# A change to a kernel

A Trainium2 kernel in raw Bass. Each change is traced through the code before it is run; then its result is given, and at the end why.

## The inputs

From the reference program:

~~~python
D_MODEL = 1024
BATCH = 1
SEQ = 512
DEPTH = 2
N_MIXERS = 2
N_HGRN_LAYERS = (DEPTH + 1) // 2
N_DSA_LAYERS = DEPTH // 2
HGRN_EXPAND = 128
HGRN_HEADS = D_MODEL // HGRN_EXPAND
HGRN_DK = HGRN_EXPAND
HGRN_DV = D_MODEL // HGRN_HEADS
HGRN_CHUNK = 32
ATT_HEADS = 16
ATT_HEAD_DIM = D_MODEL // ATT_HEADS
ATT_KV_HEADS = 2
ATT_GROUP = ATT_HEADS // ATT_KV_HEADS
IDX_HEADS = 8
IDX_HEAD_DIM = 64
TOPK_MAX = 256
Q_BLOCK = 128
DSA_SPLITS = (ATT_HEADS * ATT_HEAD_DIM, ATT_KV_HEADS * ATT_HEAD_DIM, ATT_KV_HEADS * ATT_HEAD_DIM,
              IDX_HEADS * IDX_HEAD_DIM, IDX_HEAD_DIM, IDX_HEADS)
DSA_IN_WIDTH = sum(DSA_SPLITS)
REL_BUCKETS = 32
REL_MAX_DIST = 128
D_FF = 2816
CONV_WIDTH = 3
EPS = 1e-6
NEG_BIG = -1e30
TINY = 1e-30
N_MIXERS_2 = 3
GRID_W = 64
N_HEADS = 16
HEAD_DIM = D_MODEL // N_HEADS
N_KV_HEADS = 4
ROPE_THETA = 10000.0
HY_ORDER = 2
HY_EMB_DIM = 33
HY_FILTER_WIDTH = 64
HY_FAST_DECAY = 0.3
HY_SLOW_DECAY = 1.5
HY_TARGET = 1e-2
S5_GROUP = 16
def setup_inputs(seed=0):
    out = dict(first_inputs(seed))
    for name, value in second_inputs(seed + 1).items():
        if name != "x":
            out[name + "_2"] = value
    return out
def setup_inputs(seed=0):
    import zlib
    import numpy as np
    out = dict(_drawn_inputs(seed))
    spreads = {}
    factors = {'rel_bias': 4.501,
     'ffn_conv_b': 3.834,
     'norm1_g_2': 4.652,
     'norm2_g_2': 6.547,
     'final_g_2': 2.957,
     'attn_q_gain_2': 8.0,
     'attn_k_gain_2': 8.0,
     'hy_conv_b_2': 4.749,
     'hy_f_b1_2': 4.105,
     'hy_f_b2_2': 3.017,
     'hy_f_freq_2': 8.0,
     'ffn_conv_b_2': 8.0}
    for name, (base, spread) in spreads.items():
        noise = np.random.default_rng([zlib.crc32(name.encode()), seed]).standard_normal(out[name].shape)
        drawn = base * np.exp(spread * noise) if base else spread * noise
        out[name] = __import__('jax').numpy.asarray(drawn.astype(out[name].dtype))
    for name, factor in factors.items():
        out[name] = (out[name] * factor).astype(out[name].dtype)
    return out
~~~

## The kernel

This version passes the check below. Parts that the changes do not touch are left out, as marked.

~~~python
import math
from contextlib import ExitStack
import numpy as np
import concourse.bass as bass
from concourse import mybir
F = mybir.dt.float32
R = mybir.dt.float32r
ALU = mybir.AluOpType
ACTF = mybir.ActivationFunctionType
AX_X = mybir.AxisListType.X
MUL, ADD, SUB = ALU.mult, ALU.add, ALU.subtract
L = 512
D = 1024
NT = D // 128
DFF = 2816
CW = 2048
NRAW, NW = 3, 3
# ... lines 18 to 27 left out
STAT, OB, HB = 7, 3, 7
# ... lines 29 to 50 left out
def _vec_layout():
    at = 0
    for name, n in (
        ("attn_norm", 16), ("ffn_norm", 16), ("final_norm", 8), ("gate_norm", 1), ("lower", 8),
# ... lines 55 to 62 left out
def shape_constants():
# ... lines 64 to 100 left out
    deltas = np.abs(np.linspace(math.log(1e-2) / 1.5, math.log(1e-2) / 0.3, D, dtype=f32))
    decay = np.exp(-tl[:, None] * deltas[None, :]).astype(f32)
    c["decay"] = decay[order].reshape(4, 128, D).transpose(1, 0, 2)
# ... lines 104 to 113 left out
    def then_inc(self, sem, by):
        return self
# ... lines 116 to 120 left out
    def wait_ge(self, sem, value):
        if self.e is not None and self.seen.get(sem, 0) < value:
            self.seen[sem] = value
            self.e.wait_ge(sem, value)
# ... lines 125 to 131 left out
    def activation(self):
        return self.e.activation if self.e else nothing
# ... lines 134 to 140 left out
    def tensor_tensor(self):
        return self.e.tensor_tensor if self.e else nothing
# ... lines 143 to 172 left out
class Signals:
# ... lines 174 to 176 left out
    def mark(self, name, *events, by=1):
        self.total[name] = self.total.get(name, 0) + by
        for event in events:
            self.value[event] = (name, self.total[name])
        self.newest[name.split("_")[0]] = (name, self.total[name])
        return (self.handles[name] if self.handles else None), by
    def end(self, engine, stage):
        self.value["end", stage, engine] = self.newest[engine]
    def at(self, *event):
        if self.counted is None:
            return None, 0
        name, value = self.counted[event]
        return self.handles[name], value
def stream_plan(A):
# ... lines 191 to 195 left out
        placed, at = [], 0
# ... lines 197 to 216 left out
    for j in range(4):
        w(("hgrn", "i", j), cols(hw, 2048 + 256 * j, 256))
    for j in range(4):
        w(("hgrn", "g", j), cols(hw, 3072 + 256 * j, 256))
    for h in range(8):
        w(("hgrn", "fq", h), cols(hw, 1024 + 128 * h, 128), cols(hw, 128 * h, 128))
    dense("hgrn", "out", A["hgrn_w_out"][0])
# ... lines 224 to 252 left out
    for it in items:
        late = it["i"] >= first_after
        it["r"], it["w"] = it["i"] % NRAW, (it["i"] + late) % NW
# ... lines 256 to 260 left out
def build(nc, A, out):
    ctx = ExitStack()
    with ctx:
# ... lines 264 to 267 left out
        ps = [ctx.enter_context(nc.psum_tensor(f"ps{b}", [128, 512], F)) for b in range(8)]
        x = sb([128, NT, L])
        hh, hl = sb([128, NT, L], R), sb([128, NT, L], R)
        raw = [sb([128, CW]) for _ in range(NRAW)]
        wh = [sb([128, CW], R) for _ in range(NW)]
        wl = [sb([128, CW], R) for _ in range(NW)]
        vec = sb([128, NVEC])
        ident, ones = sb([128, 128]), sb([128, 128])
        sq = [sb([128, L]) for _ in range(2)]
# ... lines 277 to 279 left out
        eps, warm = sb([128, 1]), sb([128, 1])
# ... lines 281 to 283 left out
        cact = sb([128, 8])
# ... lines 285 to 287 left out
        with ExitStack() as st:
            xt = sb([128, 4, D], stack=st)
            oh, relb, bv = sb([32, 640], stack=st), sb([32, 16], stack=st), sb([16, 640], stack=st)
        with ExitStack() as st:
            H = Memory()
            H.I = sb([128, 4, D], stack=st)
# ... lines 294 to 342 left out
        with ExitStack() as st:
            ot = sb([128, 4, D], stack=st)
        items = {it["key"]: it for it in stream_plan(A)}
        by_number = sorted(items.values(), key=lambda it: it["i"])
        def v(name, i=0, n=1):
            a, m = VEC[name]
            assert i + n <= m
            return vec[:, a + i:a + i + n]
# ... lines 351 to 354 left out
        hold = (fw["i"] + 2) % NW
# ... lines 356 to 368 left out
        Y.ef, Y.tv = [sq[0], sq[1]], [ht[0], ht[1]]
# ... lines 370 to 390 left out
        mark, at = signals.mark, signals.at
        def pe_program(pe):
            mark, at, end = signals.mark, signals.at, signals.end
            freed = [None] * 8
            def wait_bank(b):
                for event in freed[b] or ():
# ... lines 397 to 410 left out
            def project(sem, key, banks, done, then, tile=None, ready=None, rows=None):
# ... lines 412 to 419 left out
                for k in rows:
                    for event in ready(k):
                        pe.wait_ge(*at(*event))
                    for j, bk in enumerate(banks):
# ... lines 424 to 426 left out
                        if last:
                            m.then_inc(*mark(sem, done[j], *([("used", key)] if j == 1 else [])))
                            freed[bk] = then[j]
            def project_tokens(key, c0, n, o, tt, ready):
# ... lines 431 to 433 left out
                for k in range(NT):
                    for event in ready(k):
                        pe.wait_ge(*at(*event))
                    m = product(o, [((hh[:, k, c], hl[:, k, c]), (a[:, k, c0:c0 + n], b[:, k, c0:c0 + n]))], k == 0, k == NT - 1)
# ... lines 438 to 451 left out
            def normalise(stage, i):
                freed[STAT] = [("rms", stage)]
                spread(STAT, i, ("wide", stage), ("spread", stage))
                freed[STAT] = [("t", stage, 7)]
            def residual(sem, r, keys, banks, ready, tile=None, stats=True, gain=False):
# ... lines 457 to 460 left out
                if stats:
                    kinds = (0, 1) if gain else (0,)
                    for i in kinds:
                        if i == 0:
                            wait_bank(STAT)
                        pe.wait_ge(*at("sum", r, i, 5))
                        token_sums(STAT, rb[i], ones[:, 0:1], i == 0, False, to=4 * i)
                        pe.wait_ge(*at("sq", r, i, 6))
                        token_sums(STAT, (ht if i else sq)[0], ones[:, 0:1], False, False, to=4 * i).then_inc(
                            *mark("pe_stat", ("sq_used", r, i, 6)))
                    for i in kinds:
                        pe.wait_ge(*at("sq", r, i, 7))
                        token_sums(STAT, (ht if i else sq)[1], ones[:, 0:1], False, True, to=4 * i).then_inc(
                            *mark("pe_stat", ("sq_used", r, i, 7), *([("stat", r)] if i == kinds[-1] else [])))
            def begin():
                pe.wait_ge(*at("onehot"))
                pe.wait_ge(*at("rel_bias"))
                for i in range(2):
                    pe.matmul(ps[5 + i][0:16, 0:320], relb[:, :], oh[:, 320 * i:320 * i + 320], start=True, stop=True).then_inc(
                        *mark("pe_begin", ("bias_mm", i)))
                    freed[5 + i] = [("bias", i)]
                pe.wait_ge(*at("ones"))
                pe.wait_ge(*at("ident"))
                for j in range(NT + 2):
                    if j >= 2:
                        pe.wait_ge(*at("sq0", j - 2))
                        token_sums(STAT, sq[j % 2], ones[:, 0:1], j == 2, j == NT + 1).then_inc(
                            *mark("pe_begin", ("sq0_used", j - 2), *([("stat", 0)] if j == NT + 1 else [])))
                    if j >= NT:
                        continue
                    b = j % 4
                    wait_bank(b)
                    for t in range(4):
# ... lines 494 to 500 stand in the diff
                for c in range(4):
                    key = ("hgrn", "i", c)
                    a, b = w_views(items[key])
                    wait_weights(key)
                    for tt in range(4):
                        wait_bank(tt)
                    for k in range(NT):
                        for event in ready(k):
                            pe.wait_ge(*at(*event))
                        for tt in range(4):
                            t = slice(128 * tt, 128 * tt + 128)
                            m = product(ps[tt][:, 0:256], [((hh[:, k, t], hl[:, k, t]), (a[:, k, :], b[:, k, :]))], k == 0, k == NT - 1)
                            if k == NT - 1:
                                m.then_inc(*mark("pe_hgrn", ("i_mm", c, tt), *([("used", key)] if tt == 3 else [])))
                                freed[tt] = [("i", c, tt)]
                for c in range(4):
                    project("pe_hgrn", ("hgrn", "g", c), (0, 1) if c % 2 else (2, 3), [("g_mm", 2 * c + i) for i in range(2)],
                            [[("g", 2 * c + i)] for i in range(2)], ready=ready)
                def head(h, rows):
                    project("pe_hgrn", ("hgrn", "fq", h), (0, 1), [("f_mm", h), ("q_mm", h)], [[("k_raw", h)], [("q", h)]], ready=ready, rows=rows)
                def scores(h, n, bk):
                    wait_bank(bk)
                    i = h % 2
                    if n is None:
                        pe.wait_ge(*at("q", h))
                        pe.wait_ge(*at("k", h))
                        a_, b_ = H.K[i], H.Q[i]
                    else:
# ... lines 529 to 542 left out
                    freed[bk] = [("collect", h, n)]
                def values(h):
# ... lines 545 to 562 left out
                    freed[OB] = [("o", h)]
                def head_sums(h):
                    wait_bank(HB)
                    pe.wait_ge(*at("o2", h))
                    token_sums(HB, sq[h % 2], ones[:, 0:1], True, True).then_inc(*mark("pe_hgrn", ("o2_sum", h)))
                    freed[HB] = [("rms", "head", h)]
                def head_spread(h):
                    spread(HB, (h + 1) % 2, ("wide", "head", h), ("spread", "head", h))
                    freed[HB] = [("m", h)]
                head(0, None)
                n_level = 0
                for h in range(8):
                    for i, n in enumerate(ORDER):
                        if h < 7 and i < NT:
# ... lines 577 to 586 left out
                residual("pe_hgrn", 1, [("hgrn", "out", j) for j in range(4)], ((2, 3), (4, 5)),
                         lambda k: [("h", "mix", k, "hi"), ("h", "mix", k, "lo")])
                end("pe", "hgrn")
            def ffn(n):
# ... lines 591 to 609 left out
                def down(gi):
# ... lines 611 to 613 left out
                    residual(sem, r0 + gi, [(stage, "down", gi, j) for j in range(4)], ((0, 1), (4, 5)),
                             lambda k: [("a", n, t0 + k, "hi"), ("a", n, t0 + k, "lo")],
                             tile=lambda k: (N.ah[:, (t0 + k) % ACT_RING, :], N.al[:, (t0 + k) % ACT_RING, :]),
                             stats=last, gain=n == 1)
# ... lines 618 to 629 left out
                if n in ADA:
                    ada_finish(ADA[n][2])
                    freed[6] = [("mod", n)]
                end("pe", stage)
            def attend(units, logits, value, o_of, M, s_ready, o_done):
# ... lines 635 to 637 left out
                for i in range(n + lag + 1):
                    u = i - lag
                    if 0 <= u < n:
# ... lines 641 to 647 left out
                        freed[b] = [("pt", s_ready, u)]
                    if i < n:
# ... lines 650 to 652 left out
                        freed[b] = [("logits_read", s_ready, i)]
# ... lines 654 to 675 left out
            def dsa():
# ... lines 677 to 685 left out
                for k in range(NT):
                    for o, c in ((ps[4][:, :], slice(0, 128)), (ps[5][0:8, :], slice(128, 136))):
                        m = product(o, [((a[:, k, c], b[:, k, c]), (hh[:, k, :], hl[:, k, :]))], k == 0, k == NT - 1)
                        if k == NT - 1:
                            m.then_inc(*mark("pe_dsa", *([("ki_mm",)] if c.start == 0 else [("wi_mm",), ("used", key)])))
                freed[4] = [("ki",)]
# ... lines 692 to 696 left out
                freed[5] = [("wi",)]
# ... lines 698 to 701 left out
                for tt in range(1, 4):
                    keys = 128 * (tt + 1)
                    for h in range(8):
# ... lines 705 to 709 left out
                        freed[b] = [("relu", n)]
# ... lines 711 to 716 left out
                freed[2] = [("dv",)]
# ... lines 718 to 729 left out
                freed[5], freed[6] = ([("h", "dsa_o", j, "hi"), ("h", "dsa_o", j, "lo")] for j in (6, 7))
# ... lines 731 to 733 left out
            def end_and_modulated():
                freed[STAT] = [("r2",)]
                spread(STAT, 1, ("wide", "attn", 1), ("spread", "attn"))
                spread(6, 0, ("wide", "attn", 0), ("spread", "final"))
                freed[STAT] = [("t", "attn", 7)]
                freed[6] = [("x", 9, 7)]
            def attention():
                ready = lambda k: [("h", "attn", k, "hi"), ("h", "attn", k, "lo")]
                waiting = dict(middle=[], end=[])
                def rotate_middle(n):
# ... lines 744 to 748 left out
                    token_sums(b1, sq[n % 2], T.pairs[:, :], True, True).then_inc(*mark("pe_attn", ("rot_sum", n)))
                    freed[b1] = [("rms", "rot", n)]
# ... lines 751 to 753 left out
                    freed[b2] = [("rot_sin", n)]
                def rotate_end(n):
                    b1 = ((4, 5), (6, 7))[n % 2][0]
                    spread(b1, n % 2, ("wide", "rot", n), ("spread", "rot", n))
                    freed[b1] = [("rot", n)]
# ... lines 759 to 768 left out
                for tt in range(4):
# ... lines 770 to 773 left out
                    freed[b] = [("av", tt)]
# ... lines 775 to 790 left out
                freed[5], freed[6] = ([("h", "attn_o", j, "hi"), ("h", "attn_o", j, "lo")] for j in (6, 7))
# ... lines 792 to 794 left out
            def hyena():
                ready = lambda k: [("h", "hy", k, "hi"), ("h", "hy", k, "lo")]
                for c in range(12):
                    project("pe_hy", ("hy", "in", c), ((0, 1), (2, 3))[c % 2], [("u_mm", 2 * c + i) for i in range(2)],
                            [[("u", 2 * c + i)] for i in range(2)], ready=ready)
                    if c in (3, 6):
# ... lines 801 to 810 left out
                        freed[4] = [("a_read", c // 6)]
                fwh, fwl = w_views(fw)
                ivh, ivl = w_views(iv)
                def filters(i):
                    for lt in range(4):
# ... lines 816 to 821 left out
                        freed[b] = [("filter", i, lt)]
                def filter_norm(i):
# ... lines 824 to 829 left out
                    freed[7] = [("norm", i)]
                def transform(name, i, ft, srcs):
                    wait_weights(("hy", "fw"))
                    for half, b in enumerate(((4, 5), (0, 1))[ft]):
# ... lines 834 to 840 left out
                        freed[b] = [(name, i, ft, "even" if half == 0 else "all")]
# ... lines 842 to 845 left out
                def tokens(i):
                    cq = i % 4
                    for half in range(2):
# ... lines 849 to 857 left out
                        freed[b] = [("z", i, half, "lo")]
                def invert(i):
                    wait_weights(("hy", "iv"))
                    for ft in range(2):
                        pe.wait_ge(*at("y", i, ft, "hi"))
                        pe.wait_ge(*at("y", i, ft, "lo"))
                        for ct in range(2):
# ... lines 865 to 873 left out
                            if ft == 1:
                                m.then_inc(*mark("pe_hy", ("out_mm", i, ct), *([("used", ("hy", "iv"))] if i == 7 and ct == 1 else [])))
                                freed[b] = [("conv_read", i, ct)]
# ... lines 877 to 908 left out
            def finish():
                freed[STAT] = [("rms", "final2")]
                spread(STAT, 1, ("wide", "final2"), ("spread", "final2"))
                for tt in range(4):
                    for half in range(2):
# ... lines 914 to 920 left out
                        freed[b] = [("out", tt, half)]
            begin()
            end("pe", "begin")
            normalise("hgrn", 0)
            hgrn()
            normalise("ffn0", 1)
            ffn(0)
            normalise("dsa", 0)
            dsa()
            normalise("ffn1", 1)
# ... lines 931 to 933 left out
            normalise("ffn2", 0)
            ffn(2)
            normalise("hy", 1)
            hyena()
            normalise("ffn3", 0)
            ffn(3)
            finish()
        def act_program(act):
# ... lines 942 to 945 left out
            def split(number):
                if number >= len(by_number):
                    return
                it = by_number[number]
                n, w = it["kt"] * it["n"], it["w"]
                act.wait_ge(*at("raw", it["key"]))
                if it["special"]:
                    act.wait_ge(*at("w_free", it["key"]))
                elif it["before"] is not None:
                    act.wait_ge(*at("used", by_number[it["before"]]["key"]))
                act.activation(wh[w][:, 0:n], raw[it["r"]][:, 0:n], ACTF.Copy).then_inc(*mark("act_hi", ("hi", it["key"])))
            def ahead(key):
                split(items[key]["i"] + NW)
            def rms(i, heads, bank, n, done, name):
                w = 4 * heads
                act.wait_ge(*at(*done))
                act.activation(rc[i][:, 0:w], ps[bank][:, 0:w], ACTF.Sqrt, bias=eps[:, 0:1], scale=1.0 / n).then_inc(*mark("act_stat", name))
            def shifted(stage, shift):
                for j in range(NT):
                    t = ht[j % 2]
                    if shift is None:
                        act.wait_ge(*at("t", stage, j))
                        m = act.activation(hh[:, j, :], t[:, :], ACTF.Copy)
                    else:
                        act.wait_ge(*at("t", stage, j))
                        m = act.activation(hh[:, j, :], t[:, :], ACTF.Identity, bias=mod[:, shift + j:shift + j + 1])
                    m.then_inc(*mark("act_h", ("h", stage, j, "hi")))
            def normalise(stage, i, r, shift=None):
                rms(i, 1, STAT, D, ("stat", r), ("rms", stage))
                shifted(stage, shift)
            def squares(r, j, gain):
                if j == 4:
                    act.activation(warm[:, :], eps[:, :], ACTF.Sqrt).then_inc(*mark("act_stat"))
                for i in ((0, 1) if gain else (0,)):
                    g = v("final_norm", j) if i else 1.0
                    act.wait_ge(*at("x", r, j))
                    if j == 0:
                        dst = rb[i]
                    else:
                        dst = (ht if i else sq)[j % 2]
                        if j >= 3:
                            act.wait_ge(*at("sum", r, i, j - 2))
                    act.activation(dst[:, :], x[:, j, :], ACTF.Square, scale=g).then_inc(*mark("act_sq", ("sq", r, i, j)))
            def residual(r, keys, stats=True, gain=False):
                for n in range(4):
                    if stats:
                        squares(r, 2 * n, gain)
                        squares(r, 2 * n + 1, gain)
                    ahead(keys[n])
            def begin():
# ... lines 996 to 1005 stand in the diff
                act.activation(lbt[:, 1, :], lbt[:, 0, :], ACTF.Exp).then_inc(*mark("act_hgrn", ("lb", 1)))
                for c in range(4):
                    for tt in range(4):
                        act.wait_ge(*at("i_mm", c, tt))
                        act.copy(H.I[:, tt, 256 * c:256 * c + 256], ps[tt][:, 0:256]).then_inc(*mark("act_hgrn", ("i", c, tt)))
                    ahead(("hgrn", "i", c))
                act.wait_ge(*at("scratch"))
                for c in range(4):
                    for i in range(2):
                        j, b = 2 * c + i, ((0, 1) if c % 2 else (2, 3))[i]
                        act.wait_ge(*at("g_mm", j))
                        act.activation(H.M[:, j, :], ps[b][:, :], ACTF.Sigmoid).then_inc(*mark("act_hgrn", ("sg", j)))
                    ahead(("hgrn", "g", c))
                def head_inputs(h):
                    i = h % 2
                    act.wait_ge(*at("f_mm", h))
                    if h >= 2:
                        act.wait_ge(*at("level", h - 2, 8))
                    act.activation(H.P[i][:, :], ps[0][:, :], ACTF.Sigmoid).then_inc(*mark("act_hgrn", ("f", h)))
                    if h >= 2:
                        act.wait_ge(*at("scores", h - 2, None))
                    act.activation(H.K[i][:, :], ps[0][:, :], ACTF.Sigmoid, scale=-1.0).then_inc(*mark("act_hgrn", ("k_raw", h)))
                    act.wait_ge(*at("q_mm", h))
                    act.copy(H.Q[i][:, :], ps[1][:, :]).then_inc(*mark("act_hgrn", ("q", h)))
                    act.wait_ge(*at("lb", 5))
                    act.wait_ge(*at("k_raw", h))
                    act.activation(H.K[i][:, :], H.K[i][:, :], ACTF.Copy, scale=lbt[:, 3, h:h + 1]).then_inc(*mark("act_hgrn", ("k", h)))
                def head_rms(h):
                    rms((h + 1) % 2, 1, HB, 128, ("o2_sum", h), ("rms", "head", h))
# ... lines 1035 to 1041 left out
                ahead(("hgrn", "fq", 0))
                for h in range(8):
# ... lines 1044 to 1054 left out
                    act.activation(sq[i][:, :], ps[OB][:, :], ACTF.Square).then_inc(*mark("act_hgrn", ("o2", h)))
                    if h >= 2:
                        act.wait_ge(*at("m_o", h - 2))
                    else:
                        act.wait_ge(*at("h", "hgrn", 6 + h, "lo"))
                    act.activation(ht[i][:, :], ps[OB][:, :], ACTF.Copy, scale=v("gate_norm")).then_inc(*mark("act_hgrn", ("o", h)))
                    if h < 7:
                        ahead(("hgrn", "fq", h + 1))
                head_rms(7)
                act.wait_ge(*at("spread", "head", 7))
                for j in range(NT):
                    act.wait_ge(*at("m", j))
                    act.activation(hh[:, j, :], H.M[:, j, :], ACTF.Copy).then_inc(*mark("act_h", ("h", "mix", j, "hi")))
                residual(1, [("hgrn", "out", j) for j in range(4)])
                end("act", "hgrn")
# ... lines 1070 to 1081 left out
            def ffn(n, before):
# ... lines 1083 to 1088 left out
                def conv(cv, tile, b, dst, name):
                    wt, bias = cv
                    act.activation(dst[:, :], ps[b][:, :], ACTF.Identity, bias=bias(tile), scale=wt(offset, tile)).then_inc(
                        *mark("act_ffn", (name + "_0", n, tile)))
                for gi, (p0, p1) in enumerate(GROUPS):
                    for p in range(p0, p1):
                        for i in range(2):
# ... lines 1096 to 1101 left out
                            act.activation(N.sg[i][:, :], N.yg[i][:, :], ACTF.Silu).then_inc(*mark("act_ffn", ("silu", n, t)))
# ... lines 1103 to 1110 left out
                        for i in range(2):
# ... lines 1112 to 1116 left out
                            act.activation(N.ah[:, s, :], N.yu[i][:, :], ACTF.Copy).then_inc(*mark("act_ffn", ("a", n, t, "hi")))
# ... lines 1118 to 1125 left out
                residual(r0 + gi, [(stage, "down", gi, j) for j in range(4)], gain=n == 1)
                end("act", stage)
            def attend(units, M, stage, soften, o_stage):
                n, lag = len(units), len(M.P) - 1
                sem = f"act_{stage}"
                def finish(u):
                    h, tt, keys = units[u]
                    if h % 2 == 1 and tt == 3:
                        j = h // 2
                        act.wait_ge(*at("value", stage, u))
                        act.activation(hh[:, j, :], ps[OBANK[j % 2]][:, :], ACTF.Copy).then_inc(*mark("act_h", ("h", o_stage, j, "hi")))
# ... lines 1137 to 1150 left out
            def dsa(before):
# ... lines 1152 to 1173 left out
                for tt in range(1, 4):
                    keys = 128 * (tt + 1)
                    for h in range(8):
# ... lines 1177 to 1179 left out
                        act.activation(S.relu[n % 2][:, 0:keys], ps[(4, 5, 6)[n % 3]][:, 0:keys], ACTF.Relu).then_inc(
# ... lines 1181 to 1195 left out
                def soften(u):
# ... lines 1197 to 1205 left out
                    act.activation(S.P[k][:, 0:keys], S.Lg[u % 2][:, 0:keys], ACTF.Exp, bias=S.nm[:, c], scale=1.0,
# ... lines 1207 to 1210 left out
            def end_and_modulated():
                r1, r2, t = rc[0][:, 0:4], rc[1][:, 0:4], rc[1][:, 4:8]
                act.wait_ge(*at("stat", 8))
                act.activation(r1, ps[STAT][:, 0:4], ACTF.Sqrt, bias=eps[:, 0:1], scale=1.0 / D).then_inc(*mark("act_stat", ("r1",)))
                act.wait_ge(*at("r2"))
                act.activation(r2, t, ACTF.Sqrt, bias=eps[:, 0:1], scale=1.0 / D).then_inc(*mark("act_stat", ("r2_root",)))
                shifted("attn", 0)
            def attention(before):
                fence(before)
                waiting = []
                def rotate(n, b, gain):
# ... lines 1222 to 1225 left out
                    act.activation(T.qg[i][:, :], ps[b][:, :], ACTF.Copy, scale=gain).then_inc(*mark("act_attn", ("rot_g", n)))
                    if n >= 2:
                        act.wait_ge(*at("rot_sum", n - 2))
                    act.activation(sq[i][:, :], ps[b][:, :], ACTF.Square).then_inc(*mark("act_attn", ("rot_sq", n)))
                def turn(new, banks, gain):
                    for n in waiting:
                        rms(n % 2, 2, ((4, 5), (6, 7))[n % 2][0], 64, ("rot_sum", n), ("rms", "rot", n))
                    waiting[:] = new
                    for i, n in enumerate(new):
                        rotate(n, banks[i], gain)
# ... lines 1236 to 1246 left out
                def soften(u):
# ... lines 1248 to 1251 left out
                    act.activation(T.P[k][:, :], ps[u % 3][:, :], ACTF.Exp, bias=T.nm[:, c], scale=0.125,
# ... lines 1253 to 1256 left out
            def hyena(before):
                fence(before)
                for c in range(12):
                    for i in range(2):
                        t, b = 2 * c + i, ((0, 1), (2, 3))[c % 2][i]
                        act.wait_ge(*at("u_mm", t))
                        act.activation(Y.u[:, t, :], ps[b][:, :], ACTF.Identity, bias=v("hy_cb", t), scale=v("hy_cw", 24 + t)).then_inc(
                            *mark("act_hy", ("u_0", t)))
                    if c in (3, 6):
                        act.wait_ge(*at("angle", c // 6))
                        act.activation(Y.aT[:, :], Y.df[0:64, 0:L], ACTF.Sin).then_inc(*mark("act_hy", ("sine", c // 6)))
                    if c < 11:
                        ahead(("hy", "in", c))
                def filters(i):
                    for name, w, src in (("s", 0, Y.sv), ("d", 1, Y.dv)):
# ... lines 1272 to 1276 left out
                        act.activation(Y.hv[:, w], src, ACTF.Copy).then_inc(*mark("act_hy", ("f" + name, i, "hi")))
                def filter_sizes(i):
                    act.wait_ge(*at("fsv", i))
                    act.wait_ge(*at("fdv", i))
                    act.activation(Y.Fb[:, :, :], Y.Fb[:, :, :], ACTF.Abs).then_inc(*mark("act_hy", ("abs", i)))
# ... lines 1282 to 1288 left out
                def tokens(i):
                    for half in range(2):
# ... lines 1291 to 1296 left out
                        act.activation(Y.hv[:, 2, 2 * half:2 * half + 2], src, ACTF.Copy).then_inc(*mark("act_hy", ("z", i, half, "hi")))
                def y_high(i, ft):
# ... lines 1299 to 1301 left out
                    act.activation(Y.yh[:, ft], Y.A4s[ft], ACTF.Copy).then_inc(*mark("act_hy", ("y", i, ft, "hi")))
                def skip(i):
                    o, cq = divmod(i, 4)
                    for ct in range(2):
# ... lines 1306 to 1309 left out
                        act.activation(Y.tv[ct][:, :], Y.u[:, j, :], ACTF.Copy, scale=v("skip", 8 * o + j)).then_inc(*mark("act_hy", ("skip", i, ct)))
# ... lines 1311 to 1323 left out
                            tokens(i + 1)
                    y_high(i, 1)
                filters(0)
                tokens(0)
                for ft in range(2):
                    transform("KK", 0, ft)
                filter_sizes(0)
                filters(1)
                for i in range(8):
                    convolve(i)
                    if i < 7:
                        skip(i)
                    if i + 2 < 8:
                        filters(i + 2)
                skip(7)
                split(items["hy", "out", 0]["i"])
                for j in range(8):
                    if j == 6:
                        split(items["hy", "out", 1]["i"])
                        split(items["hy", "out", 2]["i"])
                    act.wait_ge(*at("uo", 4 + j // 2, j % 2))
                    act.wait_ge(*at("XX_mm", 7, 1, 1))
                    act.activation(hh[:, j, :], Y.u[:, j, :], ACTF.Copy).then_inc(*mark("act_h", ("h", "hy_o", j, "hi")))
                residual(14, [("hy", "out", j) for j in range(4)])
                end("act", "hy")
            def finish():
                rms(1, 1, STAT, D, ("stat", 17), ("rms", "final2"))
                fence("ffn3")
                for tt in range(4):
# ... lines 1353 to 1361 stand in the diff
            normalise("dsa", 0, 4)
            dsa("ffn0")
            normalise("ffn1", 1, 5)
            ffn(1, "dsa")
            end_and_modulated()
            attention("ffn1")
            normalise("ffn2", 0, 10, 24)
            ffn(2, "attn")
            normalise("hy", 1, 13, 48)
            hyena("ffn2")
            normalise("ffn3", 0, 14, 72)
            ffn(3, "hy")
            finish()
        def dve_program(dve):
            mark, at, end = signals.mark, signals.at, signals.end
            def fence(stage):
                for eng in ("pe", "act", "dve", "pool"):
                    dve.wait_ge(*at("end", stage, eng))
            def step(*name):
                return mark("dve_step", name)
            def split_low(number):
                if number >= len(by_number):
                    return
                it = by_number[number]
                n, w = it["kt"] * it["n"], it["w"]
                dve.wait_ge(*at("hi", it["key"]))
                dve.tensor_tensor(wl[w][:, 0:n], raw[it["r"]][:, 0:n], wh[w][:, 0:n].bitcast(F), SUB).then_inc(*mark("dve_lo", ("lo", it["key"])))
            def ahead(key):
                after = items[key]["i"] + NW
                if after < len(by_number) and not by_number[after]["special"]:
                    split_low(after)
            def low(dst, src, high, sem, name):
                dve.wait_ge(*at(*name, "hi"))
                dve.tensor_tensor(dst, src, high.bitcast(F), SUB).then_inc(*mark(sem, (*name, "lo")))
            def inverse(i, heads, rooted, wide):
                w = 4 * heads
                dve.wait_ge(*at(*rooted))
                dve.reciprocal(rc[i][:, 0:w], rc[i][:, 0:w]).then_inc(*step("inverse", wide))
# ... lines 1400 to 1406 stand in the diff
                    dve.wait_ge(*at("x", r, j))
                    if j >= 2:
                        dve.wait_ge(*at("h", stage, j - 2, "hi"))
                        dve.wait_ge(*at("h", stage, j - 2, "lo"))
                    dve.scalar_tensor_tensor(t[:, :], x[:, j, :], gain(j), ps[STAT][:, :], MUL, MUL).then_inc(*mark("dve_h", ("t", stage, j)))
                    dve.wait_ge(*at("h", stage, j, "hi"))
                    high = hh[:, j, :].bitcast(F)
                    if shift is None:
                        m = dve.tensor_tensor(hl[:, j, :], t[:, :], high, SUB)
# ... lines 1416 to 1424 stand in the diff
                dve.tensor_scalar(g1c[:, :], mod[:, base + 8:base + 16], 1.0, None, ADD).then_inc(*step("g1", stage, 0))
                dve.wait_ge(*at("g1", stage, 0))
                dve.tensor_tensor(g1c[:, :], g1c[:, :], v(gain, 8 * layer, 8), MUL).then_inc(*step("g1", stage, 1))
                dve.wait_ge(*at("g1", stage, 1))
                normalise(stage, i, r, lambda j: g1c[:, j:j + 1], base)
            def residual(r, banks, keys, scale=None):
                for n in range(4):
                    for i in range(2):
                        j, b = 2 * n + i, banks[n % 2][i]
                        dve.wait_ge(*at("res", r, j))
                        dve.wait_ge(*at("x", r - 1, j))
                        if scale is None:
                            m = dve.tensor_tensor(x[:, j, :], x[:, j, :], ps[b][:, :], ADD)
                        else:
                            m = dve.scalar_tensor_tensor(x[:, j, :], ps[b][:, :], mod[:, scale + j:scale + j + 1], x[:, j, :], MUL, ADD)
                        m.then_inc(*mark("dve_x", ("x", r, j)))
                    ahead(keys[n])
            def begin():
                for i in range(2):
                    dve.wait_ge(*at("bias_mm", i))
                    dve.tensor_copy(bv[:, 320 * i:320 * i + 320], ps[5 + i][0:16, 0:320]).then_inc(*mark("dve_begin", ("bias", i)))
                dve.wait_ge(*at("vec"))
# ... lines 1447 to 1458 stand in the diff
                dve.tensor_tensor(lbt[:, 0, :], lower, lower, SUB).then_inc(*mark("dve_hgrn", ("lb", 0)))
                dve.wait_ge(*at("lb", 1))
                dve.reciprocal(lbt[:, 0, :], lbt[:, 1, :]).then_inc(*mark("dve_hgrn", ("lb", 2)))
                dve.wait_ge(*at("lb", 2))
                dve.tensor_tensor(lbt[:, 1, :], lbt[:, 1, :], lbt[:, 0, :], MUL).then_inc(*mark("dve_hgrn", ("lb", 3)))
                dve.wait_ge(*at("lb", 3))
                dve.tensor_tensor(lbt[:, 2, :], lbt[:, 1, :], lbt[:, 1, :], SUB).then_inc(*mark("dve_hgrn", ("lb", 4)))
                dve.wait_ge(*at("lb", 4))
                dve.tensor_scalar(lbt[:, 3, :], lbt[:, 2, :], -1.0, 1.0, MUL, ADD).then_inc(*mark("dve_hgrn", ("lb", 5)))
                for c in range(4):
                    ahead(("hgrn", "i", c))
                for c in range(4):
                    for i in range(2):
                        j, b = 2 * c + i, ((0, 1) if c % 2 else (2, 3))[i]
                        dve.wait_ge(*at("sg", j))
                        dve.tensor_tensor(H.M[:, j, :], H.M[:, j, :], ps[b][:, :], MUL).then_inc(*mark("dve_hgrn", ("g", j)))
                    ahead(("hgrn", "g", c))
                def level(h, n):
                    i = h % 2
                    Ev, Qv, Kv, Pv, Xv = (halves(t, n) for t in (H.E[level_slot(h, n)], H.Q[i], H.K[i], H.P[i], H.X[i]))
                    dve.wait_ge(*at("q", h))
                    dve.wait_ge(*at("p", h, n))
                    if (before := level_before(h, n)) is not None:
                        dve.wait_ge(*at("scores", *before))
                    dve.tensor_tensor(Ev[:, :, 1, :], Qv[:, :, 1, :], Pv[:, :, 1, :], MUL).then_inc(*mark("dve_level", ("level_q", h, n)))
                    dve.wait_ge(*at("k", h))
                    dve.wait_ge(*(at("x_one", h) if n == 0 else at("decay", h, n)))
                    dve.tensor_tensor(Ev[:, :, 0, :], Kv[:, :, 0, :], Xv[:, :, 0, :], MUL).then_inc(*mark("dve_level", ("level", h, n)))
                    if n < 8:
# ... lines 1488 to 1519 left out
                def head_inverse(h):
                    inverse((h + 1) % 2, 1, ("rms", "head", h), ("wide", "head", h))
                for h in range(8):
# ... lines 1523 to 1528 left out
                    for k, n in enumerate(ORDER):
# ... lines 1530 to 1535 left out
                        if k == 4:
                            ahead(("hgrn", "fq", h))
# ... lines 1538 to 1543 left out
                for j in range(NT):
                    low(hl[:, j, :], H.M[:, j, :], hh[:, j, :], "dve_h", ("h", "mix", j))
                residual(1, ((2, 3), (4, 5)), [("hgrn", "out", j) for j in range(4)])
                end("dve", "hgrn")
            def ffn(n, before):
# ... lines 1549 to 1562 left out
                def ada(slot):
                    if n not in ADA:
                        return
                    for k in ada_steps(n, slot):
# ... lines 1567 to 1569 left out
                        if f == 0:
                            if b >= 2:
                                dve.wait_ge(*at("ada_sum", n, b - 2))
                            dve.wait_ge(*at("cact"))
                            m = dve.tensor_scalar(a, w[:, :], cact[:, 0:1], None, MUL)
                        else:
                            dve.wait_ge(*at("ada", n, k - 1))
                            m = dve.scalar_tensor_tensor(a, w[:, :], cact[:, f:f + 1], a, MUL, ADD)
# ... lines 1578 to 1697 left out
            def end_and_modulated():
# ... lines 1699 to 1708 left out
                dve.tensor_tensor(t, ps[STAT][:, 4:8], r1, MUL).then_inc(*step("r2_half"))
# ... lines 1710 to 1720 left out
                shifted("attn", 8, lambda j: g1c[:, j:j + 1], 0)
                dve.wait_ge(*at("spread", "final"))
                for j in range(NT):
                    dve.scalar_tensor_tensor(x[:, j, :], x[:, j, :], v("final_norm", j), ps[6][:, :], MUL, MUL).then_inc(*mark("dve_x", ("x", 9, j)))
            def attention(before):
                fence(before)
                waiting = dict(middle=[], end=[])
                def rotate_middle(n):
                    i = n % 2
                    b2 = ((4, 5), (6, 7))[i][1]
                    inverse(i, 2, ("rms", "rot", n), ("wide", "rot", n))
# ... lines 1732 to 1770 left out
            def hyena(before):
# ... lines 1772 to 1916 left out
                sizes(0)
                filter_norm(0)
                filters(1)
                for i in range(8):
                    if 0 < i < 7:
                        invert(i - 1)
                    convolve(i)
                    if i + 2 < 8:
                        filters(i + 2)
                split_low(items["hy", "out", 0]["i"])
                for j in (0, 2, 4):
                    dve.wait_ge(*at("h", "hy_o", j, "hi"))
                    dve.tensor_tensor(hl[:, j, :], Y.u[:, j, :], hh[:, j, :].bitcast(F), SUB).then_inc(*mark("dve_h", ("h", "hy_o", j, "lo")))
                invert(7)
                split_low(items["hy", "out", 1]["i"])
                split_low(items["hy", "out", 2]["i"])
                dve.wait_ge(*at("h", "hy_o", 6, "hi"))
                dve.tensor_tensor(hl[:, 6, :], Y.u[:, 6, :], hh[:, 6, :].bitcast(F), SUB).then_inc(*mark("dve_h", ("h", "hy_o", 6, "lo")))
                residual(14, ((2, 3), (4, 5)), [("hy", "out", j) for j in range(4)], scale_of("hy"))
                end("dve", "hy")
            def finish():
                inverse(1, 1, ("rms", "final2"), ("wide", "final2"))
                dve.wait_ge(*at("spread", "final2"))
                for j in range(NT):
                    dve.wait_ge(*at("x", 17, j))
                    dve.scalar_tensor_tensor(x[:, j, :], x[:, j, :], v("final2", j), ps[STAT][:, :], MUL, MUL).then_inc(*mark("dve_x", ("x", 18, j)))
                fence("ffn3")
                for tt in range(4):
                    dve.wait_ge(*at("out_turned", tt, 1))
# ... lines 1946 to 1952 stand in the diff
            normalise("dsa", 0, 4, lambda j: v("attn_norm", 8 + j))
            dsa("ffn0")
            normalise("ffn1", 1, 5, lambda j: v("ffn_norm", 8 + j))
            ffn(1, "dsa")
            end_and_modulated()
            attention("ffn1")
            modulated("ffn2", 0, 10, 0, "norm2", 3)
            ffn(2, "attn")
            modulated("hy", 1, 13, 1, "norm1", 0)
            hyena("ffn2")
            modulated("ffn3", 0, 14, 1, "norm2", 3)
            ffn(3, "hy")
            finish()
        def pool_program(pool):
            mark, at, end = signals.mark, signals.at, signals.end
            def fence(stage):
                for eng in ("pe", "act", "dve", "pool"):
                    pool.wait_ge(*at("end", stage, eng))
            def low(dst, src, high, sem, name):
                pool.wait_ge(*at(*name, "hi"))
                pool.tensor_tensor(dst, src, high.bitcast(F), SUB).then_inc(*mark(sem, (*name, "lo")))
            def residual(r, gain=False):
                for j in range(1, NT - 2):
                    for i in ((0, 1) if gain else (0,)):
                        pool.wait_ge(*at("sq", r, i, j))
                        pool.wait_ge(*(at("sum", r, i, j - 1) if j > 1 else at("sq", r, i, 0)))
                        pool.tensor_tensor(rb[i][:, :], rb[i][:, :], (ht if i else sq)[j % 2][:, :], ADD).then_inc(
                            *mark("pool_sum", ("sum", r, i, j)))
            def begin():
                pool.memset(ones[:, :], 1.0).then_inc(*mark("pool_begin", ("ones",)))
                pool.memset(eps[:, :], EPS).then_inc(*mark("pool_begin", ("eps",)))
            def hgrn():
# ... lines 1985 to 1993 left out
                end("pool", "hgrn")
            def ffn(n, before):
                fence(before)
                residual(FFN_R[n] + len(GROUPS) - 1, gain=n == 1)
# ... lines 1998 to 2053 left out
            hgrn()
            ffn(0, "hgrn")
# ... lines 2056 to 2061 left out
        def sp_program(sp):
# ... lines 2063 to 2092 left out
            weights(0, NRAW + NW)
# ... lines 2094 to 2099 left out
            weights(NRAW + NW, w0 + 6)
# ... lines 2101 to 2164 left out
def lay_out(inputs):
# ... lines 2166 to 2170 left out
    parts = {
        "attn_norm": by_feature("attn_norm"), "ffn_norm": by_feature("ffn_norm"), "final_norm": by_feature("final_norm"),
# ... lines 2173 to 2184 left out
def kernel(**inputs):
# ... lines 2186 to 2192 left out
    out = nc.dram_tensor("out_0", (1, L, D), F, kind="ExternalOutput").ap()
# ... lines 2194 to 2196 left out
~~~

## The check

Each version is built for the chip and then run in the instruction-level simulator with its race detector on. The run must end, and the outputs must be finite and agree with the reference within bounds. A version can fail by a data race, a semaphore race, a deadlock, NaN or inf, wrong values, a read of memory that it has not written, or a refusal by the build. The simulator fills memory that was never written with NaN and refuses most reads of bytes that still belong to an earlier tile.

## Change 1, to the kernel above

~~~diff
--- before.py
+++ after.py
@@ -494,7 +494,7 @@
                         pe.wait_ge(*at("xt", t))
                         m = pe.transpose(ps[b][:, 128 * t:128 * t + 128], xt[:, t, 128 * j:128 * j + 128], ident[:, :])
                     m.then_inc(*mark("pe_begin", ("x_turned", j)))
-                    freed[b] = [("x", 0, j)]
+                    freed[b] = [("x", 0, j), ("sq0", j)]
             def hgrn():
                 kw = dict(skip_group_check=True)
                 ready = lambda k: [("h", "hgrn", k, "hi"), ("h", "hgrn", k, "lo")]
@@ -996,10 +996,17 @@
                 act.dma_start(oh[:, :], A["c_onehot"]).then_inc(*mark("ld_onehot", ("onehot",), by=16))
                 act.dma_start(relb[:, :], A["rel_bias"]).then_inc(*mark("ld_relb", ("rel_bias",), by=16))
                 act.dma_start(vec[:, :], A["vec"]).then_inc(*mark("ld_vec", ("vec",), by=16))
-                for n in range(NW):
-                    split(n)
                 act.wait_ge(*at("eps"))
                 act.wait_ge(*at("vec"))
+                act.activation(cact[:, :], v("c", 0, 8), ACTF.Silu).then_inc(*mark("act_stat", ("cact",)))
+                act.activation(warm[:, :], eps[:, :], ACTF.Sqrt).then_inc(*mark("act_stat"))
+                for j in range(NT):
+                    act.wait_ge(*at("x_turned", j))
+                    if j >= 2:
+                        act.wait_ge(*at("sq0_used", j - 2))
+                    act.activation(sq[j % 2][:, :], ps[j % 4][:, :], ACTF.Square).then_inc(*mark("act_begin", ("sq0", j)))
+                    if j == 3:
+                        split(0)
             def hgrn():
                 fence("begin")
                 act.wait_ge(*at("lb", 0))
@@ -1353,9 +1360,11 @@
                     act.wait_ge(*at("out_turned", tt, 0))
                     act.copy(ot[:, tt, 0:512], ps[(2 * tt) % 4][:, :]).then_inc(*mark("act_end", ("out", tt, 0)))
             begin()
-            act.activation(cact[:, :], v("c", 0, 8), ACTF.Silu).then_inc(*mark("act_stat", ("cact",)))
             end("act", "begin")
-            normalise("hgrn", 0, 0)
+            rms(0, 1, STAT, D, ("stat", 0), ("rms", "hgrn"))
+            split(1)
+            shifted("hgrn", None)
+            split(2)
             hgrn()
             normalise("ffn0", 1, 1)
             ffn(0, "hgrn")
@@ -1400,7 +1409,7 @@
                 dve.wait_ge(*at("inverse", wide))
                 dve.tensor_copy(rb[i][:, :].rearrange("p (c f) -> p c f", c=w),
                                 rc[i][:, 0:w].unsqueeze(2).broadcast_to([128, w, 128 // heads])).then_inc(*mark("dve_stat", wide))
-            def shifted(stage, r, gain, shift):
+            def shifted(stage, r, gain, shift, within=None):
                 dve.wait_ge(*at("spread", stage))
                 for j in range(NT):
                     t = ht[j % 2]
@@ -1416,9 +1425,11 @@
                     else:
                         m = dve.scalar_tensor_tensor(hl[:, j, :], t[:, :], mod[:, shift + j:shift + j + 1], high, ADD, SUB)
                     m.then_inc(*mark("dve_h", ("h", stage, j, "lo")))
-            def normalise(stage, i, r, gain, shift=None):
+                    if j == 1 and within:
+                        within()
+            def normalise(stage, i, r, gain, shift=None, within=None):
                 inverse(i, 1, ("rms", stage), ("wide", stage))
-                shifted(stage, r, gain, shift)
+                shifted(stage, r, gain, shift, within)
             def modulated(stage, i, r, layer, gain, first):
                 base = 48 * layer + 8 * first
                 dve.wait_ge(*at("mod", 2 if layer else 1))
@@ -1447,12 +1458,7 @@
                 for j in range(NT):
                     dve.wait_ge(*at("x_turned", j))
                     dve.tensor_copy(x[:, j, :], ps[j % 4][:, :]).then_inc(*mark("dve_x", ("x", 0, j)))
-                    dve.wait_ge(*at("x", 0, j))
-                    if j >= 2:
-                        dve.wait_ge(*at("sq0_used", j - 2))
-                    dve.tensor_tensor(sq[j % 2][:, :], x[:, j, :], x[:, j, :], MUL).then_inc(*mark("dve_begin", ("sq0", j)))
-                for n in range(2):
-                    split_low(n)
+                split_low(0)
             def hgrn():
                 split_low(2)
                 lower = v("lower", 0, 8)
@@ -1946,7 +1952,7 @@
                     dve.tensor_copy(ot[:, tt, 512:1024], ps[(2 * tt + 1) % 4][:, :]).then_inc(*mark("dve_end", ("out", tt, 1)))
             begin()
             end("dve", "begin")
-            normalise("hgrn", 0, 0, lambda j: v("attn_norm", j))
+            normalise("hgrn", 0, 0, lambda j: v("attn_norm", j), within=lambda: split_low(1))
             hgrn()
             normalise("ffn0", 1, 1, lambda j: v("ffn_norm", j))
             ffn(0, "hgrn")
~~~

### Trace

1. The diff, hunk by hunk.
   - PE `begin`: `freed[b]` for banks 0 to 3 gains `("sq0", j)`.
   - ACT `begin`: the three early `split(n)` calls go. The Silu into `cact`, a Sqrt into `warm`, and a loop of eight Squares from `ps[j % 4]` into `sq[j % 2]` come in, on a new semaphore `act_begin`, with `split(0)` after j = 3.
   - ACT main: the Silu line goes. `normalise("hgrn", 0, 0)` becomes `rms`, `split(1)`, `shifted`, `split(2)`.
   - DVE `shifted` and `normalise`: an optional `within` callback runs after j = 1.
   - DVE `begin`: the square loop and its waits go, and `split_low(0)` alone stays.
   - DVE main: `split_low(1)` is passed as `within`.

2. Does PE still wait for the right producer of `sq`? PE waits `at("sq0", j - 2)`. The only mark of `("sq0", j)` is now ACT's `mark("act_begin", ("sq0", j))`. Values run 1 to 8, raised by one engine in program order. At PE j = 2 the wait is for 1, at j = 5 for 4, at j = 9 for 8. The name cannot resolve to the old `dve_begin`, since that mark is removed. How handles are created is left out; the class keeps totals by name.

3. Reuse of `sq`. ACT j = 0 and 1 write fresh buffers. At j = 2 ACT waits `sq0_used 0`, raised by the `token_sums` that reads `sq[0]`. At j = 7 it waits `sq0_used 5`. The last readers, 6 and 7, are behind `("stat", 0)`, which shares its mark with `sq0_used 7`. ACT's `rms` waits for that before any later ACT write of `sq`. This closes.

4. Can the PE and ACT loops wait on each other? PE at j = 4 waits `sq0 2`, then bank 0 through `("x", 0, 0)` and `("sq0", 0)`. ACT reaches `sq0 2` once `x_turned 2` and `sq0_used 0` are in, and PE raised both in iteration 2. At j = 7 PE needs `sq0 5`, `x 0 3` and `sq0 3`, all of them earlier work. No cycle. `split(0)` at ACT j = 3 waits only for raw item 0, whose load is an initial one. SP's leading lines are left out, but the change adds no event of SP's that PE's j = 4 needs.

5. PSUM overwrite. Bank 0 holds block 0 until PE turns block 4. It now has two readers, DVE's `tensor_copy(x[:, j, :], ps[j % 4][:, :])` and ACT's Square. `freed[b] = [("x", 0, j), ("sq0", j)]` covers both. In `hgrn` the wait on bank `tt` covers blocks 4 to 7 in the same way. The write after read is ordered.

6. Are the two readers of one bank ordered against each other? For j = 0, ACT waits `x_turned 0` and then reads all 128 partitions of `ps[0]`. DVE waits `x_turned 0` and then reads the same 128 × 512. ACT has no wait on `("x", 0, 0)`, and DVE has none on `("sq0", 0)`. One increment releases both. For j = 5 the bank is `ps[1]`: ACT waits `x_turned 5` and `sq0_used 3`, DVE waits `x_turned 5`. `sq0_used 3` was raised in PE's iteration 5 before those transposes, so it delays nothing. For j = 7, `ps[3]` is released to both together. The Trainium skill's page "PSUM — Partial Sum Buffer" states that ScalarE and VectorE accesses to one bank and quadrant at the same time raise `PSUM_COLLISION`, read against read included, and that colliding readers mostly get wrong data. All four quadrants are shared here. Before the change DVE alone read these banks: it copied to `x` and squared `x` from SBUF. This access pair is new and nothing orders it.

7. Do the printed lines elsewhere keep two engines apart on a bank? For `g`, DVE waits `at("sg", j)` before reading `ps[b]` after ACT. For the output, ACT takes `ps[(2 * tt) % 4]` and DVE `ps[(2 * tt + 1) % 4]`, which are different banks. For `OB`, ACT performs both visible reads. Those places are ordered or disjoint; `begin` now is neither.

8. The moved splits. ACT order is `split(0)` inside the loop, `rms`, `split(1)`, `shifted`, `split(2)`. DVE order is eight copies, `split_low(0)`, `inverse`, `shifted` with `split_low(1)` after j = 1, then `split_low(2)` at the head of `hgrn`.
   - `hi` 0 comes after ACT's Square 3, which needs only PE's iteration 3. DVE meets it after its last copy.
   - `hi` 1 is issued before ACT's `shifted`, so DVE's wait after j = 1 cannot depend on `t` 2.
   - `hi` 2 needs ACT's `shifted` finished, hence `t` 7. DVE has issued `t` 7 before `split_low(2)`.
   - ACT then waits `lb 0`, which follows `split_low(2)`, whose `hi` 2 ACT has already issued.

   No cycle appears.

9. Raw and weight slots. Items 0, 1 and 2 use raw 0, 1, 2 and three distinct weight slots, with `before` None. The first later split is item 3, from `ahead(("hgrn", "i", 0))`, after all three. The order of `act_hi` and `dve_lo` marks stays 0, 1, 2, 3.

10. Operands and their writers. The Silu and Sqrt follow the waits on `vec` and `eps`. `cact` still marks its event before DVE's `at("cact")`. `warm` belongs to ACT alone. The Square takes fp32 PSUM to fp32 SBUF, which is legal for ScalarE.

11. The `begin` fence. `end("act", "begin")` takes ACT's newest mark, `act_begin` 8, the last instruction there. `end("dve", "begin")` takes `lo` of item 0, after the copies. PE's end is its last sum. `xt` is read by PE only, so scratch reuse in `hgrn` stays behind it. ACT and DVE work after the marks touches `rc`, `rb`, `ht`, `hh`, `hl` and weight slots, none of them in the scratch stack printed.

12. Values. Squaring the PSUM copy equals squaring `x` up to rounding, and the sum is over the same eight blocks.

13. Weighing. Semaphore counts, weight splits, buffer reuse and the fence hold. The one open fault is step 6: ACT and DVE read the same PSUM bank in all quadrants, released by one event, in each of eight trips. By the chip's rule that is a bank conflict, and no wait separates the pair on any schedule. What remains unsure is whether the race detector counts two reads of one bank as a conflict; if it looks only for pairs with a write, the wait on `("sq0", j)` closes everything and the version would pass. The forecast leans to the bank conflict at the first block.

Verdict before the run: it fails with a data race (chance of passing: 45 in 100).

### Result

The version failed with a data race.

~~~text
PsumBankConflict: PSUM bank conflict (core 0): Activation READ(ps0) and the earlier DVE READ(ps0) both use PSUM bank 0, partitions 0-31, and nothing orders them: the earlier instruction is DVE instruction #3 and engine Activation is only synchronized with DVE instructions through #0.
Prior Instruction I-3866 : DVE TensorCopy wait:S[pe_begin]>=3 out=[dt.float32@sb1_set:[[4096, 128], [1, 512]]] in=[dt.float32@ps0_set:[[512, 128], [1, 512]]]  update:S[dve_x]++1
Current Instruction I-751 : ACT Activation wait:S[pe_begin]>=3 out=[dt.float32@sb16_set:[[512, 128], [1, 512]]] in=[dt.float32@ps0_set:[[512, 128], [1, 512]], 0, 1, 0] func=ActivationFunctionType.Square  update:S[act_begin]++1
~~~

## Trying a fix

Step 6 found it: I-3866, the DVE copy, and I-751, the Square, both wait only for `pe_begin` 3, `x_turned` 0 after two `bias_mm` marks, and both read `ps0`. The repair must order all eight pairs; an ACT wait on `("x", 0, j)` does, keeping the PSUM source.

~~~diff
--- before.py
+++ after.py
@@ -1003,4 +1003,5 @@
                 for j in range(NT):
                     act.wait_ge(*at("x_turned", j))
+                    act.wait_ge(*at("x", 0, j))
                     if j >= 2:
                         act.wait_ge(*at("sq0_used", j - 2))
~~~

Each Square now follows the DVE copy of the same block, and PE still waits for both readers before it turns block j + 4 into that bank, so successive trips are ordered too. The new wait cannot close a cycle: the printed copies need only `x_turned`, the bias products and `vec`, never an ACT event. No count or space changes. The main risk is a second fault from the moved splits that rests on left-out SP lines. Chance of passing: 88 in 100.

The patched version passed the check.

The pass confirms that the missing order between the two readers was the fault and that the moved splits and the longer `freed[b]` list hold in the simulator; the patched version was not run on a chip. The patch cures the fault. It gives up only the overlap of the two reads of one block; the `x_turned` wait beside the new one is now redundant, since DVE's copy already follows that event. The printed lines show no other place to mend. The try's words "never an ACT event" are too broad: ACT issues the loads of `vec`, `oh` and `relb`, and from j = 2 on PE waits for `("sq0", j - 2)` before it turns block j. These events all come earlier in ACT's program than the new wait of trip j, so no cycle closes.

## Why change 1 failed

The Trainium skill's page "PSUM — Partial Sum Buffer" decides it: two engines must not use one bank and quadrant at once, reads against reads included. It measures `PSUM_COLLISION` and mostly wrong data for colliding readers, so a chip would be exposed as well. Before the change these lines were safe because DVE did both the copy and the square, and took the square from `x` in SBUF.

The trace in hindsight. Step 6 decided it. The result settles the doubt of step 13: the detector does count two reads of one bank as a conflict. Step 5 holds as well, but the wait on `("sq0", j)` that it describes only keeps PE from overwriting the bank. Step 9 rested on left-out lines for `before` being None and for the distinct weight slots of items 0 to 2, and step 2 noted that the creation of the semaphore handles is left out. The patched version keeps the moved splits, the `within` callback and the `act_begin` marks, so its pass supports steps 8 to 11 in the simulator only.

To carry over. When a change lets a second engine read or write a PSUM bank and quadrant that another engine also uses, look for an order between the two accesses themselves, by a direct wait or through a third engine. A wait by the next writer for both of them does not order them against each other.
